# A change to a kernel

A Trainium2 kernel in Tile. Each change is traced through the code before it is run; then its result is given, and at the end why.

## The inputs

From the reference program:

~~~python
D_MODEL = 1024
BATCH = 1
SEQ = 128
DEPTH = 2
DEC_BATCH = 1
DEC_SEQ = 1024
PAST_LEN = 128
GRID_W = 64
HEAD_DIM = 64
N_ATT_HEADS = 4
ATT_WIDTH = N_ATT_HEADS * 2 * HEAD_DIM
N_FOURIER_GROUPS = 4
FOURIER_GROUP_DIM = 64
FOURIER_WIDTH = N_FOURIER_GROUPS * FOURIER_GROUP_DIM
N_GMLP_HEADS = 4
GMLP_HEAD_DIM = 64
GMLP_WIDTH = N_GMLP_HEADS * GMLP_HEAD_DIM
CHUNK = 128
MIX_WIDTH = ATT_WIDTH + FOURIER_WIDTH + GMLP_WIDTH
IN_WIDTH = 4 * ATT_WIDTH + 2 * FOURIER_WIDTH + 3 * GMLP_WIDTH
ROPE_THETA = 10000.0
DEEPNORM_ALPHA = (2.0 * DEPTH) ** 0.25
DEEPNORM_BETA = (8.0 * DEPTH) ** -0.25
LN_EPS = 1e-5
RMS_EPS = 1e-5
BLOCK_Q = 128
kernel_name = 'hybrid_diffattn_fnet_gmlp_flow_step'
_drawn_inputs = setup_inputs
def setup_inputs(seed: int = 0) -> dict:
    key = jax.random.key(seed)
    ks = jax.random.split(key, 20)
    f32 = jnp.float32
    def nrm(k, shape, s):
        return jax.random.normal(k, shape, f32) * s
    return {
        'x_prompt': nrm(ks[0], (BATCH, SEQ, D_MODEL), 1.0),
        'x_sample': nrm(ks[1], (DEC_BATCH, DEC_SEQ, D_MODEL), 1.0),
        'c': nrm(ks[2], (DEC_BATCH, D_MODEL), 1.0),
        'cache_k': nrm(ks[3], (DEC_BATCH, DEPTH, N_ATT_HEADS, PAST_LEN, 2 * HEAD_DIM), 1.0),
        'cache_v': nrm(ks[4], (DEC_BATCH, DEPTH, N_ATT_HEADS, PAST_LEN, 2 * HEAD_DIM), 1.0),
        'c_ctx': nrm(ks[5], (D_MODEL,), 1.0),
        'w_ada': nrm(ks[6], (DEPTH, D_MODEL, 3 * D_MODEL), D_MODEL ** -0.5),
        'b_ada': nrm(ks[7], (DEPTH, 3 * D_MODEL), 0.02),
        'w_in': nrm(ks[8], (DEPTH, D_MODEL, IN_WIDTH), D_MODEL ** -0.5),
        'w_out': nrm(ks[9], (DEPTH, MIX_WIDTH, D_MODEL), DEEPNORM_BETA * MIX_WIDTH ** -0.5),
        'lam_q1': nrm(ks[10], (DEPTH, HEAD_DIM), 0.1),
        'lam_k1': nrm(ks[11], (DEPTH, HEAD_DIM), 0.1),
        'lam_q2': nrm(ks[12], (DEPTH, HEAD_DIM), 0.1),
        'lam_k2': nrm(ks[13], (DEPTH, HEAD_DIM), 0.1),
        'subln_w': 1.0 + nrm(ks[14], (DEPTH, 2 * HEAD_DIM), 0.02),
        'fourier_w': nrm(ks[15], (DEPTH, N_FOURIER_GROUPS, FOURIER_GROUP_DIM, FOURIER_GROUP_DIM), FOURIER_GROUP_DIM ** -0.5),
        'gmlp_ws': nrm(ks[16], (DEPTH, N_GMLP_HEADS, CHUNK, CHUNK), CHUNK ** -0.5),
        'gmlp_bs': nrm(ks[17], (DEPTH, N_GMLP_HEADS, CHUNK), 0.02),
        'ln_g': 1.0 + nrm(ks[18], (DEPTH, D_MODEL), 0.02),
        'ln_b': nrm(ks[19], (DEPTH, D_MODEL), 0.02),
    }
def setup_inputs(seed=0):
    import zlib
    import numpy as np
    out = dict(_drawn_inputs(seed))
    spreads = {}
    factors = {'cache_k': 6.319,
     'cache_v': 5.984,
     'lam_q1': 8.0,
     'lam_k1': 8.0,
     'lam_q2': 5.034,
     'lam_k2': 4.164,
     'subln_w': 8.0,
     'gmlp_bs': 8.0}
    for name, (base, spread) in spreads.items():
        noise = np.random.default_rng([zlib.crc32(name.encode()), seed]).standard_normal(out[name].shape)
        drawn = base * np.exp(spread * noise) if base else spread * noise
        out[name] = __import__('jax').numpy.asarray(drawn.astype(out[name].dtype))
    for name, factor in factors.items():
        out[name] = (out[name] * factor).astype(out[name].dtype)
    return out
~~~

## The kernel

This version passes the check below.

~~~python
import math
from contextlib import ExitStack
import numpy as np
import concourse.bass as bass
import concourse.tile as tile
from concourse import mybir
from concourse._compat import with_exitstack
F32 = mybir.dt.float32
F32R = mybir.dt.float32r
AF = mybir.ActivationFunctionType
ALU = mybir.AluOpType
AX = mybir.AxisListType
D = 1024
L = 2
H = 4
SEQ_S = 1024
SEQ_P = 128
NT = 9
TOK = 1152
CH = 384
KT = 8
ALPHA = (2.0 * L) ** 0.25
LN_EPS = 1e-5
RMS_EPS = 1e-5
LAM_INIT = [0.8 - 0.6 * math.exp(-0.3 * l) for l in range(L)]
SWAP = [k ^ 16 for k in range(32)]
PACE = 2
EARLY, LATE = 200, 0
FILL = [1500, 1500, 1700, 3000]
U_Q, U_K, U_V, U_G, U_F, U_GF, U_U, U_VM, U_GM = 0, 4, 8, 12, 16, 18, 20, 22, 24
X_TAGS = {"wr": ("wraw", "woraw", "wada", "tabr", "mr", "ba"), "z": ("zz", "sh", "gt", "vT", "h32", "gmt", "gmg", "fot", "vs", "bd", "pqp", "ws", "kc", "vc", "Pp"), "Q": ("Q", "bdr", "wsr"),
          "sq": ("sq", "wft", "dftp", "msq", "bds")}
X_BUFS = {"wr": 2, "z": 3, "Q": 2, "sq": 3, "X": 2}
X_TAGS = {n: t for t, names in X_TAGS.items() for n in names}
def f(ap):
    return ap.bitcast(F32)
@with_exitstack
def backbone_step(ctx, tc, xs, xp, cT, w_ada, b_ada, w_in, w_out, ckT, cv, lamv, sub, wf, wsT, bsT,
                  ln_g, ln_b, cst, rope, dft, y_s, y_p, new_k, new_v):
    nc = tc.nc
    pe, dve, act, pool, sp = nc.tensor, nc.vector, nc.scalar, nc.gpsimd, nc.sync
    cp = ctx.enter_context(tc.tile_pool(name="cp", bufs=1))
    hp = ctx.enter_context(tc.tile_pool(name="hp", bufs=1))
    wp = ctx.enter_context(tc.tile_pool(name="wp", bufs=3))
    bp = ctx.enter_context(tc.tile_pool(name="bp", bufs=1))
    st = ctx.enter_context(tc.tile_pool(name="st", bufs=4))
    ps = ctx.enter_context(tc.tile_pool(name="ps", bufs=1, space=bass.MemoryType.PSUM))
    dr = ctx.enter_context(tc.tile_pool(name="dr", bufs=1, space=bass.MemoryType.DRAM))
    def psS(shape=(128, 3, 512), name="S"):
        return ps.tile(list(shape), F32, name=name, tag="S", bufs=2)
    def psM(shape=(128, 512), name="mm"):
        return ps.tile(list(shape), F32, name=name, tag="mm", bufs=2)
    def tW(shape, name="w", dt=F32R):
        return wp.tile(list(shape), dt, name=name, tag="W", bufs=3)
    def tX(shape, name="x", dt=F32):
        tag = X_TAGS.get(name, "X")
        return wp.tile(list(shape), dt, name=name, tag=tag, bufs=X_BUFS[tag])
    def tB(tag, shape, name, dt=F32R):
        return bp.tile(list(shape), dt, name=name, tag=tag, bufs=2)
    def tR(shape=(128, TOK), name="r", dt=F32):
        return bp.tile(list(shape), dt, name=name, tag="R", bufs=3)
    def tP(shape=(128, TOK), name="p", dt=F32):
        return bp.tile(list(shape), dt, name=name, tag="P", bufs=3)
    def tA(shape=(128, 2, NT, 256), name="a", dt=F32R):
        return bp.tile(list(shape), dt, name=name, tag="A", bufs=1)
    def small(shape, name, bufs=3, dt=F32):
        return st.tile(list(shape), dt, name=name, tag=name, bufs=bufs)
    cs = cp.tile([128, 256], F32, name="cs")
    sp.dma_start(cs, cst[:, 0:256])
    ident, onesm = cs[:, 0:128], cs[:, 128:256]
    rp = cp.tile([128, 2, SEQ_S], F32, name="rp")
    epsr = cp.tile([128, 1], F32, name="epsr")
    halfn = cp.tile([128, 1], F32, name="halfn")
    dve.memset(epsr, RMS_EPS)
    dve.memset(halfn, -0.5)
    sel2 = cp.tile([128, 2, 2], F32, name="sel2")
    dve.memset(sel2, 0.0)
    for c in range(2):
        dve.memset(sel2[:, c, c:c + 1], 1.0)
    csil = cp.tile([128, KT, 2], F32, name="csil")
    modT = [cp.tile([128, 2, KT, 2], F32, name=f"modT{l}") for l in range(L)]
    gate_d = dr.tile([L, 2, D], F32, name="gate_d")
    x1_d = [dr.tile([128, D], F32, name=f"x1_{t}") for t in range(NT)]
    mix_d = [dr.tile([128, NT, 6, 128], F32, name=f"mix_{l}") for l in range(L)]
    neglam = cp.tile([128, L], F32, name="neglam")
    subs = cp.tile([128, L], F32, name="subs")
    def silu_c():
        c_in = tX([128, KT * 2], "zz")
        sp.dma_start(c_in, cT)
        e = tX([128, KT * 2], "gt")
        t = act.activation(e, c_in, AF.Tanh, scale=0.5)
        with tc.issue_after(t.ins):
            act.preload_act_table_set("natural_log_exp_and_others")
        dve.tensor_scalar(e, e, 0.5, 0.5, op0=ALU.mult, op1=ALU.add)
        dve.tensor_tensor(csil.rearrange("p k c -> p (k c)"), c_in, e, op=ALU.mult)
    def small_consts():
        lt = tX([128, 512], "lamt")
        sp.dma_start(lt, lamv.partition_broadcast(128))
        pr = tX([128, 256], "lamp")
        dve.tensor_tensor(pr, lt[:, 0:256], lt[:, 256:512], op=ALU.mult)
        s = tX([128, 4], "gt")
        dve.tensor_reduce(s, pr.rearrange("p (a d) -> p a d", a=4), axis=AX.X, op=ALU.add)
        act.activation(s, s, AF.Exp)
        sb = tX([128, L], "zz")
        sp.dma_start(sb, sub)
        for l in range(L):
            dve.scalar_tensor_tensor(neglam[:, l:l + 1], s[:, L + l:L + l + 1], -LAM_INIT[l], s[:, l:l + 1],
                                     op0=ALU.add, op1=ALU.subtract)
            dve.tensor_scalar(subs[:, l:l + 1], sb[:, l:l + 1], -0.5 * (1.0 - LAM_INIT[l]), None, op0=ALU.mult)
    def mods_bias(l, part):
        ba = tX([2, D], "ba")
        sp.dma_start(ba, b_ada[l, part * D:(part + 1) * D].partition_broadcast(2))
        return ba
    def mods_finish(l, part, acc, ba):
        for n in range(2):
            dve.tensor_tensor(ba[:, n * 512:(n + 1) * 512], acc[n], ba[:, n * 512:(n + 1) * 512], op=ALU.add)
        if part == 2:
            sp.dma_start(gate_d[l], ba)
            return
        pt = psM((128, KT, 2), "modt")
        for kt in range(KT):
            pe.transpose(pt[:, kt, :], ba[:, kt * 128:(kt + 1) * 128], ident[0:2, 0:2])
        if part == 1:
            dve.tensor_scalar(modT[l][:, 1], pt, 1.0, None, op0=ALU.add)
        else:
            dve.tensor_copy(modT[l][:, 0], pt)
    def mods_first():
        ba = {part: mods_bias(0, part) for part in (1, 0)}
        acc = {1: [psM((2, 512), "macc") for _ in range(2)]}
        am = psS((2, 2, 512), "macc")
        acc[0] = [am[:, 0], am[:, 1]]
        x0 = []
        for part, tags in ((1, "AVV"), (0, "KKWW")):
            src, kt = {}, 0
            for tg in tags:
                n = 4 if tg == "A" else 2
                t = (tA((128, n, D), "wa", F32) if tg == "A" else tW((128, n, D), "wa", F32) if tg == "W"
                     else tB(tg, (128, n, D), "wa", F32))
                for i in range(0, n, 2):
                    k2 = kt + i
                    sp.dma_start(t[:, i:i + 2], w_ada[0, k2 * 128:(k2 + 2) * 128, part * D:(part + 1) * D]
                                 .rearrange("(k p) n -> p k n", p=128))
                    src[k2], src[k2 + 1] = t[:, i], t[:, i + 1]
                kt += n
            for kt in range(KT):
                for n in range(2):
                    pe.matmul(acc[part][n], lhsT=csil[:, kt, :], rhs=src[kt][:, n * 512:(n + 1) * 512],
                              start=kt == 0, stop=kt == KT - 1)
            mods_finish(0, part, acc[part], ba[part])
            if part == 1:
                x0 = [load_x0(t) for t in range(3)]
        return x0
    def mods(l, part):
        acc = [tX([128, D], "macc") for _ in range(2)]
        for kt in range(KT):
            w = tX([128, D], "wada")
            sp.dma_start(w, w_ada[l, kt * 128:(kt + 1) * 128, part * D:(part + 1) * D])
            for c in range(2):
                if kt == 0:
                    dve.tensor_scalar(acc[c], w, csil[:, kt, c:c + 1], None, op0=ALU.mult)
                else:
                    dve.scalar_tensor_tensor(acc[c], w, csil[:, kt, c:c + 1], acc[c], op0=ALU.mult, op1=ALU.add)
            yield 1000
        ba = mods_bias(l, part)
        mres = psS((2, 2, 512), "mres")
        for n in range(2):
            for c in range(2):
                pe.matmul(mres[:, n], lhsT=sel2[:, c], rhs=acc[c][:, n * 512:(n + 1) * 512], start=c == 0, stop=c == 1)
        mods_finish(l, part, [mres[:, n] for n in range(2)], ba)
        yield 1000
    def norm_stats(src):
        bs = small([128, 2, 6], "bns")
        for i in range(2):
            dve.bn_stats(bs[:, i], src[:, i * 512:(i + 1) * 512])
        mv = small([128, 2], "mv")
        dve.bn_aggr(mv, bs)
        rs = small([128, 2], "rs")
        dve.tensor_scalar(rs[:, 0:1], mv[:, 1:2], LN_EPS, None, op0=ALU.add)
        pool.tensor_tensor(rs[:, 1:2], rs[:, 0:1], halfn, op=ALU.pow)
        return mv[:, 0:1], rs[:, 1:2]
    def normalize(dst, src, on_act=False):
        mu, rstd = norm_stats(src)
        if on_act:
            nb = small([128, 1], "nb")
            dve.scalar_tensor_tensor(nb, mu, -1.0, rstd, op0=ALU.mult, op1=ALU.mult)
            act.activation(dst, src, AF.Identity, bias=nb, scale=rstd)
        else:
            dve.tensor_scalar(dst, src, mu, rstd, op0=ALU.subtract, op1=ALU.mult)
    def load_x0(t):
        xn = (tR if t % 2 else tP)((128, D), "x0")
        sp.dma_start(xn, xp if t == 8 else xs[t * 128:(t + 1) * 128])
        normalize(xn, xn)
        return xn
    Hc = {}
    def new_h():
        for c in range(3):
            Hc[c] = hp.tile([128, 2, KT, CH], F32R, name=f"H{c}", tag=f"H{c}", bufs=1)
    def make_h(l, t, xn):
        cnd = 1 if t == 8 else 0
        c, o = t // 3, (t % 3) * 128
        for half in range(2):
            ks = slice(half * 4, half * 4 + 4)
            h32 = tX([128, 4, 128], "h32")
            pt = psS((128, 4, 128), "xt")
            for j in range(4):
                kt = half * 4 + j
                pe.transpose(pt[:, j, :], xn[:, kt * 128:(kt + 1) * 128], ident)
            for j in range(4):
                kt = half * 4 + j
                sc, sh = modT[l][:, 1, kt, cnd:cnd + 1], modT[l][:, 0, kt, cnd:cnd + 1]
                if half == 0 or l:
                    act.activation(h32[:, j], pt[:, j], AF.Identity, bias=sh, scale=sc)
                else:
                    dve.tensor_scalar(h32[:, j], pt[:, j], sc, sh, op0=ALU.mult, op1=ALU.add)
            hi, lo = Hc[c][:, 0, ks, o:o + 128], Hc[c][:, 1, ks, o:o + 128]
            act.activation(hi, h32, AF.Copy)
            pool.tensor_tensor(lo, h32, f(hi), op=ALU.subtract)
    def load_unit(l, u, hi, lo, eng=pool):
        raw = tX([128, KT, 128], "wraw")
        sp.dma_start(raw, w_in[l, u].rearrange("p (k m) -> p k m", k=KT))
        act.activation(hi, raw, AF.Copy)
        eng.tensor_tensor(lo, raw, f(hi), op=ALU.subtract)
    def load_w128(l, u):
        w = tW([128, 2, KT, 128], "w128")
        load_unit(l, u, w[:, 0], w[:, 1])
        return w
    def load_w256(l, u):
        whi, wlo = tW([128, KT, 256], "whi"), tW([128, KT, 256], "wlo")
        for j in range(2):
            load_unit(l, u + j, whi[:, :, j * 128:(j + 1) * 128], wlo[:, :, j * 128:(j + 1) * 128], dve if j else pool)
        return whi, wlo
    def mm_dims(w, c, late=None):
        z = psM((128, CH), "z")
        n = 0
        for kt in range(KT):
            for a, b in ((0, 0), (0, 1), (1, 0)):
                pe.matmul(z, lhsT=w[:, a, kt, :], rhs=Hc[c][:, b, kt, :], start=n == 0, stop=n == 23)
                n += 1
            if kt == 3 and late:
                late()
            yield 486
        return z
    def mm_tok(w, ts):
        z = psM((128, len(ts), 256), "zt")
        for i, t in enumerate(ts):
            c, o = t // 3, (t % 3) * 128
            n = 0
            for kt in range(KT):
                for a in range(2):
                    pe.matmul(z[:, i, :], lhsT=Hc[c][:, a, kt, o:o + 128],
                              rhs=w[0][:, kt, :], start=n == 0, stop=False)
                    n += 1
                yield 218
            for kt in range(KT):
                pe.matmul(z[:, i, :], lhsT=Hc[c][:, 0, kt, o:o + 128],
                          rhs=w[1][:, kt, :], start=False, stop=kt == KT - 1)
                if kt % 2:
                    yield 218
        return z
    def silu_to(dst, z, tmp):
        act.activation(tmp, z, AF.Exp, scale=-1.0)
        act.activation(tmp, tmp, AF.Ln, bias=1.0)
        act.activation(tmp, tmp, AF.Exp, scale=-1.0)
        dve.tensor_tensor(dst, z, tmp, op=ALU.mult)
    def rotate(z, c, scale, dst, prompt):
        n = CH if c < 2 else 256
        zz = tX([128, CH], "zz")
        sh = tX([128, CH], "sh")
        act.activation(zz, z, AF.Copy, scale=scale)
        if c == 2:
            act.activation(prompt, zz[:, 256:384], AF.Copy)
        sl = slice(c * CH, c * CH + n)
        dve.stream_shuffle(sh[:, :n], zz[:, :n], mask=SWAP)
        pool.tensor_tensor(sh[:, :n], sh[:, :n], rp[:, 1, sl], op=ALU.mult)
        pool.tensor_tensor(zz[:, :n], zz[:, :n], rp[:, 0, sl], op=ALU.mult)
        dst = zz[:, :n] if dst is None else dst[:, sl]
        dve.tensor_tensor(dst, zz[:, :n], sh[:, :n], op=ALU.add)
        return dst
    def split_k(K, sl, src):
        for m, a, b in ((0, 0, 64), (1, 64, 0)):
            act.activation(K[a:a + 64, m, sl], src[a:a + 64], AF.Copy)
            pool.tensor_tensor(K[b:b + 64, m, sl], src[a:a + 64], f(K[a:a + 64, m, sl]), op=ALU.subtract)
    res = {}
    class KUnit:
        def __init__(self, l, h):
            self.u = (l, U_K + h)
            self.l, self.h = l, h
        def begin(self):
            K = self.K = tB("K", [128, 2, TOK], "K")
            kp = self.kp = small([128, 128], "kp", 2)
            kc = tX([128, 128], "kc")
            sp.dma_start(kc, ckT[self.l, self.h])
            split_k(K, slice(SEQ_S, TOK), kc)
            res["k", self.l, self.h] = K, kp
        def chunk(self, c, z):
            r = rotate(z, c, 1.0, None, self.kp)
            split_k(self.K, slice(c * CH, c * CH + r.shape[1]), r)
            if c == 2:
                sp.dma_start(new_k[self.l, self.h], self.kp)
    class QUnit:
        def __init__(self, l, h):
            self.u = (l, U_Q + h)
            self.key = ("q", l, h)
        def begin(self):
            self.r, self.p = tR(name="qr"), small([128, 128], "qp", 2)
            res[self.key] = self.r, self.p
        def chunk(self, c, z):
            rotate(z, c, 0.125, self.r, self.p)
    class VUnit:
        def __init__(self, l, h):
            self.u = (l, U_V + h)
            self.l, self.h = l, h
        def begin(self):
            V = self.V = tB("V", [128, 2, NT, 128], "V")
            self.vp = small([128, 128], "vp", 2)
            vc = tX([128, 128], "vc")
            sp.dma_start(vc, cv[self.l, self.h])
            act.activation(V[:, 0, 8], vc, AF.Copy)
            pool.tensor_tensor(V[:, 1, 8], vc, f(V[:, 0, 8]), op=ALU.subtract)
            res["v", self.l, self.h] = V, self.vp
        def chunk(self, c, z):
            vT = tX([128, CH], "vT")
            act.activation(vT, z, AF.Copy)
            return lambda: self.turn(c, vT)
        def turn(self, c, vT):
            V = self.V
            pt = psM((128, 3, 128), "vt")
            for j in range(3):
                pe.transpose(pt[:, j], vT[:, j * 128:(j + 1) * 128], ident)
            n = 3 if c < 2 else 2
            sl = slice(3 * c, 3 * c + n)
            act.activation(V[:, 0, sl], pt[:, :n], AF.Copy)
            if c == 2:
                act.activation(self.vp, pt[:, 2], AF.Copy)
                sp.dma_start(new_v[self.l, self.h], self.vp)
            dve.tensor_tensor(V[:, 1, sl], pt[:, :n], f(V[:, 0, sl]), op=ALU.subtract)
    class GUnit:
        def __init__(self, l, u, key):
            self.u = (l, u)
            self.key = key
        def begin(self):
            self.gs = res[self.key] = tR(name="gs")
        def chunk(self, c, z):
            silu_to(self.gs[:, c * CH:(c + 1) * CH], z, tX([128, CH], "gt"))
    finished = set()
    class Units:
        def __init__(self, units):
            self.units, self.w, self.loaded = units, {}, 0
        def load_to(self, i):
            while self.loaded <= min(i, len(self.units) - 1):
                self.w[self.loaded] = load_w128(*self.units[self.loaded].u)
                self.loaded += 1
        def gen(self, which, together=False):
            late = None
            for g in ([which] if together else [[i] for i in which]):
                self.load_to(g[-1])
                for i in g:
                    self.units[i].begin()
                for c in range(3):
                    for i in g:
                        z = yield from mm_dims(self.w[i], c, late)
                        with tc.high_priority(offset=LATE):
                            late = self.units[i].chunk(c, z)
                        if c == 0 and i == g[0]:
                            self.load_to(g[-1] + 1)
                        yield 0
                for i in g:
                    del self.w[i]
                    finished.add(self.units[i].u)
            if late:
                late()
    class Stream:
        def __init__(self, *gens):
            self.gens, self.debt = list(gens), 0.0
        def fill(self, ns):
            self.debt += ns
            while self.gens and self.debt > 0:
                try:
                    self.debt -= next(self.gens[0])
                except StopIteration:
                    self.gens.pop(0)
            if not self.gens:
                self.debt = 0.0
        def until(self, *units):
            while self.gens and not finished.issuperset(units):
                self.debt = 0.0
                self.fill(1)
        def drain(self):
            self.fill(float("inf"))
            self.debt = 0.0
    def softmax_diff(l, p1, p2, zz, name):
        rz = small([128, 2], "rz")
        dve.reciprocal(rz, zz)
        pool.tensor_scalar(p2, p2, rz[:, 1:2], neglam[:, l:l + 1], op0=ALU.mult, op1=ALU.mult)
        dve.scalar_tensor_tensor(p1, p1, rz[:, 0:1], p2, op0=ALU.mult, op1=ALU.add)
    def square_o(o, n):
        sq = tX([128, 256], "sq")
        act.activation(sq[:, :n], o, AF.Square)
        return sq
    def finish_o(l, o, ms, sq, n, gs, sl):
        pe.matmul(ms, lhsT=onesm, rhs=sq[:, :n], start=True, stop=True)
        dve.scalar_tensor_tensor(gs[:, sl], o, subs[:, l:l + 1], gs[:, sl], op0=ALU.mult, op1=ALU.mult)
        m = tX([128, 256], "msq")[:, :n]
        act.activation(m, ms, AF.Identity, bias=epsr)
        act.activation(sq[:, :n], m, AF.Ln)
        act.activation(sq[:, :n], sq[:, :n], AF.Exp, scale=-0.5)
        pool.tensor_tensor(m, m, sq[:, :n], op=ALU.mult)
        pool.tensor_tensor(m, m, sq[:, :n], op=ALU.mult)
        pool.tensor_tensor(gs[:, sl], gs[:, sl], sq[:, :n], op=ALU.mult)
        dve.scalar_tensor_tensor(gs[:, sl], m, 3.0, gs[:, sl], op0=ALU.subtract, op1=ALU.mult)
    class Head:
        def __init__(self, l, h):
            self.l, self.h = l, h
            (self.K, self.kp), (self.qr, self.qp) = (res.pop((n, l, h)) for n in "kq")
        def begin_values(self):
            (self.V, self.vp), self.gs = (res.pop((n, self.l, self.h)) for n in "vg")
        def pack(self, p):
            qr, qs = self.qr, slice(p * 256, p * 256 + 256)
            Q = self.Q = tX([128, 3, 256], "Q", F32R)
            act.activation(Q[0:64, 0], qr[0:64, qs], AF.Copy)
            act.activation(Q[64:128, 0], qr[0:64, qs], AF.Copy)
            act.activation(Q[64:128, 1], qr[64:128, qs], AF.Copy)
            act.activation(Q[0:64, 1], qr[64:128, qs], AF.Copy)
            pool.tensor_tensor(Q[0:64, 2], qr[0:64, qs], f(Q[0:64, 0]), op=ALU.subtract)
            pool.tensor_tensor(Q[64:128, 2], qr[64:128, qs], f(Q[64:128, 1]), op=ALU.subtract)
            return Q
        def score(self, Q, i, m, zz):
            S, K = psS(), self.K
            ql = slice((i % 2) * 128, (i % 2) * 128 + 128)
            r = slice(64 * m, 64 * m + 64)
            for n in range(3):
                pe.matmul(S[:, n, :CH], lhsT=Q[:, m, ql], rhs=K[:, m, n * CH:(n + 1) * CH],
                          start=True, stop=False)
                pe.matmul(S[:, n, :CH], lhsT=Q[r, 2, ql], rhs=K[r, m, n * CH:(n + 1) * CH],
                          start=False, stop=True)
            nm = small([128, 1], "nm", 4)
            dve.tensor_reduce(nm, S[:, :, :CH], axis=AX.XY, op=ALU.max, negate=True)
            P = tP(name="P")
            act.activation(P.rearrange("p (c k) -> p c k", c=3), S[:, :, :CH], AF.Exp, bias=nm,
                           accum_out=zz[:, m:m + 1])
            return P
        def transpose(self, i, a):
            if i % 2 == 0:
                self.A = tA()
            T = psS((128, 3, 4, 128), "T")
            ql = slice((i % 2) * 128, (i % 2) * 128 + 128)
            for kt in range(NT):
                pe.transpose(T[:, kt // 3, kt % 3, :], a[:, kt * 128:(kt + 1) * 128], ident)
            hi = self.A[:, 0, :, ql].rearrange("p (c k) q -> p c k q", c=3)
            lo = self.A[:, 1, :, ql].rearrange("p (c k) q -> p c k q", c=3)
            act.activation(hi, T[:, :, 0:3], AF.Copy)
            dve.tensor_tensor(lo, T[:, :, 0:3], f(hi), op=ALU.subtract)
        def values(self, p):
            pv = psS((128, 2, 256), "pv")
            for kt in range(NT):
                for e, (a, b) in enumerate(((0, 0), (0, 1), (1, 0))):
                    pe.matmul(pv[:, 0, :], lhsT=self.V[:, a, kt, :], rhs=self.A[:, b, kt, :],
                              start=kt == 0 and e == 0, stop=kt == 8 and e == 2)
            sq = square_o(pv[:, 0], 256)
            return lambda: finish_o(self.l, pv[:, 0], pv[:, 1], sq, 256, self.gs, slice(p * 256, (p + 1) * 256))
        def store(self):
            sp.dma_start(mix_d[self.l][:, :, self.h, :], self.gs.rearrange("p (t k) -> p t k", t=NT))
        def prompt(self):
            l = self.l
            nm = small([128, 2], "nmp", 2)
            zz = small([128, 2], "zzp", 2)
            P = tX([128, 2, 128], "Pp")
            for m in range(2):
                S = psM((128, 128), "sp")
                r = slice(64 * m, 64 * m + 64)
                pe.matmul(S, lhsT=self.qp[r, :], rhs=self.kp[r, :], start=True, stop=True)
                dve.tensor_reduce(nm[:, m:m + 1], S, axis=AX.X, op=ALU.max, negate=True)
                act.activation(P[:, m], S, AF.Exp, bias=nm[:, m:m + 1], accum_out=zz[:, m:m + 1])
                yield 0.5 * PACE
            softmax_diff(l, P[:, 0], P[:, 1], zz, "p")
            yield 0.5 * PACE
            pt = psM((128, 128), "atp")
            pe.transpose(pt, P[:, 0], ident)
            aT = self.qp
            act.activation(aT, pt, AF.Copy)
            yield 0.5 * PACE
            pv = psM((128, 2, 128), "pvp")
            pe.matmul(pv[:, 0], lhsT=self.vp, rhs=aT, start=True, stop=True)
            sq = square_o(pv[:, 0], 128)
            yield 0.5 * PACE
            finish_o(l, pv[:, 0], pv[:, 1], sq, 128, self.gs, slice(SEQ_S, TOK))
    STEPS = 28
    def attention(l, fill):
        hd = Qn = None
        turn = None
        done = None
        side = Stream()
        for n in range(8 * H + 2):
            h, i = min(n // 8, H - 1), n % 8
            if n < 8 * H:
                if i == 0:
                    fill.until((l, U_K + h), (l, U_Q + h), (l, U_V + h))
                    hd = Head(l, h)
                    Qn = hd.pack(0)
                if i % 2 == 0:
                    Q = Qn
                zz = small([128, 2], "zz2", 4)
                with tc.high_priority(offset=EARLY):
                    p1 = hd.score(Q, i, 0, zz)
                with tc.high_priority(offset=EARLY):
                    side.fill(1)
                yield h
                with tc.high_priority(offset=EARLY):
                    p2 = hd.score(Q, i, 1, zz)
                if i % 2 == 0 and i < 6:
                    Qn = hd.pack(i // 2 + 1)
                with tc.high_priority(offset=EARLY):
                    side.fill(1)
                yield h
            if done:
                if done[1] == 0:
                    fill.until((l, U_G + done[0].h))
                    done[0].begin_values()
                with tc.high_priority(offset=EARLY):
                    finish = done[0].values(done[1])
                with tc.high_priority(offset=EARLY):
                    side.fill(1)
                yield h
                with tc.high_priority(offset=EARLY):
                    finish()
                if done[1] == 0:
                    side.gens.append(done[0].prompt())
                if done[1] == 3:
                    with tc.high_priority(offset=EARLY):
                        side.drain()
                    done[0].store()
                done = None
            if turn:
                th, ti, ta = turn
                with tc.high_priority(offset=EARLY):
                    th.transpose(ti, ta)
                if ti % 2 == 1:
                    done = th, ti // 2
                turn = None
                with tc.high_priority(offset=EARLY):
                    side.fill(1)
                yield h
            if n < 8 * H:
                with tc.high_priority(offset=EARLY):
                    softmax_diff(l, p1, p2, zz, "s")
                turn = hd, i, p1
    TG = [[0, 1], [2, 3], [4, 5], [6, 7], [8]]
    def local_u(l):
        ug = res["u", l] = tB("V", [128, NT, 256], "ug", F32)
        w = load_w256(l, U_U)
        for ts in TG:
            z = yield from mm_tok(w, ts)
            act.activation(ug[:, ts[0]:ts[-1] + 1], z, AF.Copy)
        w = load_w256(l, U_GM)
        for ts in TG:
            z = yield from mm_tok(w, ts)
            t = tX([128, 2, 256], "gmt")[:, :len(ts)]
            g = tX([128, 2, 256], "gmg")[:, :len(ts)]
            silu_to(g, z, t)
            sl = ug[:, ts[0]:ts[-1] + 1]
            pool.tensor_tensor(sl, sl, g, op=ALU.mult)
    def local_vm(l):
        vm = res["vm", l] = tB("K", [128, NT, 256], "vm", F32)
        w = load_w256(l, U_VM)
        for ts in TG:
            z = yield from mm_tok(w, ts)
            n = len(ts) * H
            v = vm[:, ts[0]:ts[-1] + 1]
            act.activation(v, z, AF.Copy)
            mv = small([128, 2 * H, 2], "mvv", 2)
            rs = small([128, 2 * H], "rsv", 2)
            for i in range(n):
                b6 = small([128, 6], "b6", 4)
                dve.bn_stats(b6, v[:, i // H, (i % H) * 64:(i % H) * 64 + 64])
                dve.bn_aggr(mv[:, i], b6)
            dve.tensor_scalar(rs[:, :n], mv[:, :n, 1], LN_EPS, None, op0=ALU.add)
            pool.tensor_tensor(rs[:, :n], rs[:, :n], halfn.to_broadcast([128, n]), op=ALU.pow)
            yield 0
            for i in range(n):
                sl = v[:, i // H, (i % H) * 64:(i % H) * 64 + 64]
                dve.tensor_scalar(sl, sl, mv[:, i, 0:1], rs[:, i:i + 1], op0=ALU.subtract, op1=ALU.mult)
    def local_f(l):
        ff = [tX((128, 4, 256), "ff") for _ in range(2)]
        fp = small([128, 1, 256], "fp", 1)
        res["f", l] = ff, fp
        w = load_w256(l, U_F)
        for ts in TG:
            z = yield from mm_tok(w, ts)
            t = ts[0] % 4
            act.activation(fp if ts[0] == 8 else ff[ts[0] // 4][:, t:t + 2], z, AF.Copy)
    def local_gmlp(l):
        ug, vm = (res.pop((n, l)) for n in ("u", "vm"))
        bs = small([128, H], "bs", 1)
        sp.dma_start(bs, bsT[l])
        vr = tA((128, 2, NT, 256), "vr")
        for j in range(2):
            cj = slice(j * 128, (j + 1) * 128)
            ws = tX([128, 2, 128], "ws")
            sp.dma_start(ws, wsT[l, :, 2 * j:2 * j + 2])
            wsr = tX([128, 2, 2, 128], "wsr", F32R)
            split(wsr[:, 0], wsr[:, 1], ws)
            split(vr[:, 0, :, cj], vr[:, 1, :, cj], vm[:, :, cj], dve if j else pool)
            mg = tP((128, NT, 128), "mg")
            for hh in range(2):
                h = 2 * j + hh
                ch = slice(h * 64, (h + 1) * 64)
                for t0, t1 in ((0, 5), (5, 9)):
                    s = psS((128, t1 - t0, 64), "sg")
                    for n, (a, b) in enumerate(((0, 0), (0, 1), (1, 0))):
                        pe.matmul(s, lhsT=wsr[:, a, hh, :], rhs=vr[:, b, t0:t1, ch], start=n == 0, stop=n == 2)
                    dve.scalar_tensor_tensor(mg[:, t0:t1, hh * 64:(hh + 1) * 64], s, bs[:, h:h + 1],
                                             ug[:, t0:t1, ch], op0=ALU.add, op1=ALU.mult)
                    yield 400
            mt = tP((128, NT, 128), "mt")
            pt = psS((128, 3, 4, 128), "mtt")
            for t in range(NT):
                pe.transpose(pt[:, t // 3, t % 3], mg[:, t], ident)
            act.activation(mt.rearrange("p (a t) k -> p a t k", a=3), pt[:, :, 0:3], AF.Copy)
            sp.dma_start(mix_d[l][:, :, 4 + j, :], mt)
            yield 1000
    def split(hi, lo, src, eng=None):
        act.activation(hi, src, AF.Copy)
        (eng or pool).tensor_tensor(lo, src, f(hi), op=ALU.subtract)
    def fourier_weights(l, j):
        wt = tX([128, 64], "wft")
        sp.dma_start(wt, wf[l, j])
        bd = tX([128, 2, 128], "bd")
        pool.memset(bd, 0.0)
        pw = psS((128, 2, 64), "pw")
        bds = tX([128, 2, 128], "bds")
        sp.dma_start(bds, cst[:, 256:512].rearrange("p (q k) -> p q k", q=2))
        for q in range(2):
            pe.matmul(pw[:, q], lhsT=bds[:, q], rhs=wt, start=True, stop=True)
        for g in range(2):
            r = slice(64 * g, 64 * g + 64)
            dve.tensor_copy(bd[r, :, 64 * g:64 * g + 64], pw[r])
        bdr = tX([128, 2, 2, 128], "bdr", F32R)
        split(bdr[:, 0], bdr[:, 1], bd)
        return bdr
    def fourier_tables(l, eo, tab):
        for hf in range(2):
            raw = tX((128, 2, 512), "tabr")
            sp.dma_start(raw, dft[eo, hf].rearrange("p (a n) -> p a n", a=2))
            sl = slice(2 * hf, 2 * hf + 2)
            split(tab[0][:, sl], tab[1][:, sl], raw, dve if hf else pool)
    PASSES = ((0, 0), (0, 1), (1, 0))
    def local_fourier(l):
        gsf = [res.pop(("gf", l, j)) for j in range(2)]
        ff, fp = res.pop(("f", l))
        tab = {1: (tB("K", [128, 4, 512], "tabk"), tB("V", [128, 4, 512], "tabv"))}
        fourier_tables(l, 1, tab[1])
        yield 0
        bdr, fo = [], []
        for j in range(2):
            cj = slice(j * 128, (j + 1) * 128)
            w = tW((128, 4, 4, 128), "fo")
            fo.append(w)
            for eo, op in ((1, ALU.subtract), (0, ALU.add)):
                t = tX((128, 4, 128), "fot")
                dve.tensor_tensor(t, ff[0][:, :, cj], ff[1][:, :, cj], op=op)
                split(w[:, 2 * eo], w[:, 2 * eo + 1], t)
            yield 0
        ta = tA((128, 2, 4, 512), "taba")
        tab[0] = ta[:, 0], ta[:, 1]
        fourier_tables(l, 0, tab[0])
        dftp = tX((128, 256), "dftp")
        sp.dma_start(dftp, cst[:, 512:768])
        for j in range(2):
            cj = slice(j * 128, (j + 1) * 128)
            bdr = fourier_weights(l, j)
            w = fo[j]
            PQ = tW((128, 2, 2, 2, 256), "PQ")
            F = res["F", l, j] = tR(name="F")
            sp_ = psS((128, 256), "dftp")
            pe.matmul(sp_, lhsT=fp[:, 0, cj], rhs=dftp, start=True, stop=True)
            pq = tX((128, 2, 256), "pqp", F32R)
            act.activation(pq[:, 0], sp_, AF.Copy)
            dve.tensor_tensor(pq[:, 1], sp_, f(pq[:, 0]), op=ALU.subtract)
            yield 500
            e512 = small([128, 2, 2], "e512", 2, F32R)
            for eo in (1, 0):
                s = psM((128, 2, 256), "dft")
                n = 0
                for lt in range(4):
                    for a, b in PASSES:
                        pe.matmul(s, lhsT=w[:, 2 * eo + a, lt, :], rhs=tab[eo][b][:, lt, :],
                                  start=n == 0, stop=n == 11)
                        n += 1
                    yield 650
                act.activation(PQ[:, 0, :, eo, :], s, AF.Copy)
                dve.tensor_tensor(PQ[:, 1, :, eo, :], s, f(PQ[:, 0, :, eo, :]), op=ALU.subtract)
            for b in range(2):
                dve.tensor_copy(e512[:, b], f(PQ[:, b, 1, 0, 0:1]).to_broadcast([128, 2]))
                dve.memset(f(PQ[:, b, 1, 0, 0:1]), 0.0)
            uv = psS((128, 3, 512), "uv")
            for n, (a, b) in enumerate(PASSES):
                pe.matmul(uv[:, 2, 128:130], lhsT=bdr[:, a, 0], rhs=e512[:, b], start=n == 0, stop=n == 2)
            for q in range(2):
                for n, (a, b) in enumerate(PASSES):
                    pe.matmul(uv[:, q], lhsT=bdr[:, a, q], rhs=PQ[:, b, q], start=n == 0, stop=n == 2)
            n = 0
            for q in range(2):
                for a, b in PASSES:
                    pe.matmul(uv[:, 2, 0:128], lhsT=bdr[:, a, q], rhs=pq[:, b, q * 128:(q + 1) * 128],
                              start=n == 0, stop=n == 5)
                    n += 1
            yield 2500
            U = uv[:, 0].rearrange("p (e k) -> p e k", e=2)
            vs = tX((128, 2, 256), "vs")
            act.activation(vs, uv[:, 1].rearrange("p (e k) -> p e k", e=2), AF.Copy)
            act.activation(F[:, 512:513], uv[:, 2, 128:129], AF.Copy)
            act.activation(F[:, SEQ_S:], uv[:, 2, 0:128], AF.Copy)
            dve.tensor_tensor(F[:, 0:512].rearrange("p (k e) -> p e k", e=2), U, vs, op=ALU.add)
            dve.tensor_tensor(F[:, 1022:513:-2], U[:, 0, 1:], vs[:, 0, 1:], op=ALU.subtract)
            dve.tensor_tensor(F[:, 1023:512:-2], U[:, 1], vs[:, 1], op=ALU.subtract)
            (pool if j == 0 else dve).tensor_tensor(F, F, gsf[j], op=ALU.mult)
    def load_w_out(l):
        wo = {}
        def load(kt, hi, lo):
            raw = tX((128, D), "woraw")
            sp.dma_start(raw, w_out[l, kt * 128:(kt + 1) * 128, :])
            split(hi, lo, raw, dve if kt % 2 else pool)
            wo[kt] = hi, lo
        for kt, tg in ((0, "V"), (1, "K")):
            t = tB(tg, [128, 2, D], "wob")
            load(kt, t[:, 0], t[:, 1])
            yield 0
        yield "proj"
        h2 = hp.tile([128, 6, D], F32R, name="wo2", tag="H2", bufs=1)
        for i, kt in enumerate((2, 3, 6)):
            load(kt, h2[:, 2 * i], h2[:, 2 * i + 1])
            yield 0
        yield "fourier"
        t = tB("V", [128, 2, D], "wob")
        load(7, t[:, 0], t[:, 1])
        ta = tA((128, 4, D), "woa")
        for i, kt in enumerate((4, 5)):
            load(kt, ta[:, 2 * i], ta[:, 2 * i + 1])
        return wo
    MIX = (0, 1, 2, 3, 6, 7, 4, 5)
    def out_proj(l, wo):
        gate = tR((128, D), "gate")
        ln = tB("K", [128, 2, D], "ln", F32)
        lng, lnb = ln[:, 0], ln[:, 1]
        sp.dma_start(gate, gate_d[l, 1:2, :].partition_broadcast(128))
        sp.dma_start(lng, ln_g[l:l + 1].partition_broadcast(128))
        sp.dma_start(lnb, ln_b[l:l + 1].partition_broadcast(128))
        F = [res.pop(("F", l, j)) for j in range(2)]
        if l + 1 < L:
            new_h()
        for t in (8, 0, 1, 2, 3, 4, 5, 6, 7):
            mr = tX((128, 6, 128), "mr")
            sp.dma_start(mr, mix_d[l][:, t])
            x = tP((128, D), "xr")
            sp.dma_start(x, x1_d[t] if l else (xp if t == 8 else xs[t * 128:(t + 1) * 128]))
            mx = tW((128, 2, KT, 128), "mx")
            split(mx[:, 0, 0:6], mx[:, 1, 0:6], mr, dve if t == 8 else pool)
            for j in range(2):
                split(mx[:, 0, 6 + j], mx[:, 1, 6 + j], F[j][:, t * 128:(t + 1) * 128])
            r = tX((128, D), "rr")
            for n in range(2):
                z = psM((128, 512), "y")
                ns = slice(n * 512, (n + 1) * 512)
                i = 0
                for k, kt in enumerate(MIX):
                    for a, b in PASSES:
                        pe.matmul(z, lhsT=mx[:, a, k, :], rhs=wo[kt][b][:, ns], start=i == 0, stop=i == 23)
                        i += 1
                dve.tensor_tensor(r[:, ns], z, gate[:, ns], op=ALU.mult)
                dve.scalar_tensor_tensor(r[:, ns], x[:, ns], ALPHA, r[:, ns], op0=ALU.mult, op1=ALU.add)
            if t == 8:
                sp.dma_start(gate, gate_d[l, 0:1, :].partition_broadcast(128))
            normalize(r, r, on_act=True)
            pool.tensor_tensor(r, r, lng, op=ALU.mult)
            dve.tensor_tensor(r, r, lnb, op=ALU.add)
            if l + 1 < L:
                sp.dma_start(x1_d[t], r)
                normalize(x, r, on_act=True)
                make_h(l + 1, t, x)
            else:
                sp.dma_start(y_p if t == 8 else y_s[t * 128:(t + 1) * 128], r)
    silu_c()
    new_h()
    x0 = mods_first()
    for t in range(NT):
        make_h(0, t, x0[t] if t < 3 else load_x0(t))
        if t == 2:
            small_consts()
            sp.dma_start(rp, rope)
    for l in range(L):
        units = []
        for h in range(H):
            units += [KUnit(l, h), VUnit(l, h), QUnit(l, h), GUnit(l, U_G + h, ("g", l, h))]
        proj = Units(units)
        fill = Stream(proj.gen(range(0, 3), together=True), proj.gen(range(3, 4 * H)),
                      local_vm(l), local_u(l), local_f(l))
        extra = [mods(l, 2)] + ([mods(l + 1, 0), mods(l + 1, 1)] if l + 1 < L else [])
        extra = Stream(*extra)
        with tc.manual_schedule(engines={mybir.EngineType.PE}):
            for h in attention(l, fill):
                fill.fill(FILL[h])
                extra.fill(300)
        extra.drain()
        fill.drain()
        wo = load_w_out(l)
        post = Stream(local_gmlp(l))
        fill.gens.append(Units([GUnit(l, U_GF + j, ("gf", l, j)) for j in range(2)]).gen(range(2)))
        fill.fill(1000)
        four = None
        while fill.gens:
            post.fill(700)
            fill.fill(1500)
        post.drain()
        four = Stream(local_fourier(l))
        four.drain()
        try:
            while True:
                next(wo)
        except StopIteration as e:
            wo = e.value
        out_proj(l, wo)
def _constants():
    g = np.arange
    cst = np.zeros((128, 768), np.float32)
    cst[:, 0:128] = np.eye(128)
    cst[:, 128:256] = 1.0 / 128
    a = 2 * np.pi * (np.outer(g(64), g(64)) % 64) / 64
    for i in range(2):
        s = slice(64 * i, 64 * i + 64)
        cst[s, 256 + 64 * i:320 + 64 * i] = np.cos(a)
        cst[s, 384 + 64 * i:448 + 64 * i] = -np.sin(a)
    a = 2 * np.pi * (np.outer(g(128), g(128)) % 128) / 128
    cst[:, 512:640] = np.cos(a) / math.sqrt(128 * 64)
    cst[:, 640:768] = np.sin(a) / math.sqrt(128 * 64)
    inv = (np.float32(10000.0) ** (-g(16, dtype=np.float32) / np.float32(16))).astype(np.float32)
    tok = g(SEQ_S)
    rope = np.zeros((128, 2, SEQ_S), np.float32)
    for p in range(128):
        ax, half, fr = (p % 64) // 32, (p % 32) // 16, p % 16
        pos = (tok // 64 if ax == 0 else tok % 64).astype(np.float32)
        ang = (pos * inv[fr]).astype(np.float32).astype(np.float64)
        rope[p, 0] = np.cos(ang)
        rope[p, 1] = np.sin(ang) * (1 if half else -1)
    l = g(512)[:, None]
    dft = np.zeros((2, 512, 512), np.float64)
    for eo in range(2):
        k = (2 * g(256) + eo)[None, :]
        a = 2 * np.pi * ((l * k) % 1024) / 1024
        dft[eo, :, :256] = np.cos(a) / 256
        dft[eo, :, 256:] = np.sin(a) / 256
    dft[0, :, 256] = np.where(g(512) % 2, -1.0, 1.0) / 256
    dft = dft.astype(np.float32)
    d = dft.reshape(2, 2, 2, 128, 512).transpose(0, 1, 3, 2, 4).reshape(2, 2, 128, 1024)
    return cst, rope, d
def kernel(**inputs):
    import concourse.bacc as bacc
    from concourse.bass_utils import run_bass_kernel_spmd
    a = {k: np.asarray(v) for k, v in inputs.items()}
    cst, rope, dft = _constants()
    arrays = {
        "xs": a["x_sample"][0],
        "xp": a["x_prompt"][0],
        "cT": np.stack([a["c"][0], a["c_ctx"]], -1).reshape(KT, 128, 2).transpose(1, 0, 2).reshape(128, 16),
        "w_ada": a["w_ada"],
        "b_ada": a["b_ada"].reshape(L, 1, 3 * D)[:, 0],
        "w_in": a["w_in"].reshape(L, KT, 128, 26, 128).transpose(0, 3, 2, 1, 4).reshape(L, 26, 128, 1024),
        "w_out": a["w_out"],
        "ckT": a["cache_k"][0].transpose(0, 1, 3, 2),
        "cv": a["cache_v"][0],
        "lamv": np.concatenate([a[n].reshape(-1) for n in ("lam_q1", "lam_q2", "lam_k1", "lam_k2")]).reshape(1, 512),
        "sub": a["subln_w"].T,
        "wf": a["fourier_w"].reshape(L, 2, 128, 64),
        "wsT": a["gmlp_ws"].transpose(0, 3, 1, 2),
        "bsT": a["gmlp_bs"].transpose(0, 2, 1),
        "ln_g": a["ln_g"],
        "ln_b": a["ln_b"],
        "cst": cst,
        "rope": rope,
        "dft": dft,
    }
    outs = {"y_s": (SEQ_S, D), "y_p": (SEQ_P, D), "new_k": (L, H, 128, SEQ_P), "new_v": (L, H, SEQ_P, 128)}
    arrays = {f"in_{k}_dram": np.ascontiguousarray(v) for k, v in arrays.items()}
    nc = bacc.Bacc("TRN2", target_bir_lowering=False, num_devices=1, dynamic_dma_scratch_size=1024)
    args = [nc.dram_tensor(k, v.shape, mybir.dt.from_np(v.dtype), kind="ExternalInput").ap()
            for k, v in arrays.items()]
    args += [nc.dram_tensor(f"out_{k}_dram", s, F32, kind="ExternalOutput").ap() for k, s in outs.items()]
    with tile.TileContext(nc, schedule_with_timeline_sim=True) as tc:
        backbone_step(tc, *args)
    r = run_bass_kernel_spmd(nc, [arrays], core_ids=[0]).results[0]
    o = {k: r[f"out_{k}_dram"] for k in outs}
    return (o["y_p"][None], o["y_s"][None], o["new_k"].transpose(0, 1, 3, 2)[None], o["new_v"][None])
~~~

## The check

Each version is built for the chip and then run in the instruction-level simulator with its race detector on. The run must end, and the outputs must be finite and agree with the reference within bounds. A version can fail by a data race, a semaphore race, a deadlock, NaN or inf, wrong values, a read of memory that it has not written, or a refusal by the build. The simulator fills memory that was never written with NaN and refuses most reads of bytes that still belong to an earlier tile. Tile gives a tile its slot at its first write; tiles of one tag take their slots in the order in which the code first writes them, while other ready work may be reordered; a deadlock over slots is found when the kernel is built.

## Change 1, to the kernel above

~~~diff
--- before.py
+++ after.py
@@ -28,7 +28,7 @@
 EARLY, LATE = 200, 0
 FILL = [1500, 1500, 1700, 3000]
 U_Q, U_K, U_V, U_G, U_F, U_GF, U_U, U_VM, U_GM = 0, 4, 8, 12, 16, 18, 20, 22, 24
-X_TAGS = {"wr": ("wraw", "woraw", "wada", "tabr", "mr", "ba"), "z": ("zz", "sh", "gt", "vT", "h32", "gmt", "gmg", "fot", "vs", "bd", "pqp", "ws", "kc", "vc", "Pp"), "Q": ("Q", "bdr", "wsr"),
+X_TAGS = {"wr": ("wraw", "woraw", "wada", "tabr", "mr", "ba"), "z": ("zz", "sh", "gt", "vT", "gmt", "gmg", "fot", "vs", "bd", "pqp", "ws", "kc", "vc", "Pp"), "Q": ("Q", "bdr", "wsr", "h32"),
           "sq": ("sq", "wft", "dftp", "msq", "bds")}
 X_BUFS = {"wr": 2, "z": 3, "Q": 2, "sq": 3, "X": 2}
 X_TAGS = {n: t for t, names in X_TAGS.items() for n in names}
~~~

### Trace

1. One hunk, one line: in `X_TAGS`, the name `h32` leaves tag "z" and joins "Q" beside `Q`, `bdr`, `wsr`. `X_BUFS` stays: "z" has 3 slots, "Q" has 2. No shape, index, bank or instruction changes. Only `make_h` allocates `h32`, as `tX([128, 4, 128], "h32")`.

2. Does space grow? `h32` is 4·128·4 = 2048 B per partition. "Q" is sized by `Q` at 3·256·4 = 3072 B, and "z" keeps 2048 B from `gmt`, `fot`, `vs`. Both tags keep their size; closed.

3. Does dtype or operand legality change? `h32` stays F32 and keeps its SBUF space and engines; a slot is only bytes, and each tile has its own dtype from `wp.tile(list(shape), dt, ...)`. Nothing changes.

4. First use, `make_h(0, t, ...)` for t = 0..8. Each half writes `h32` from `pt` on ACT or DVE, then `act.activation(hi, h32, AF.Copy)` and `pool.tensor_tensor(lo, h32, f(hi), ...)` read it. `hi` and `lo` lie in `Hc[c]` of the first `new_h()`, whose H0, H1, H2 slots are empty. Two slots rotate, t=0 half 0, t=0 half 1, t=1 half 0 and so on, each freed by its `lo`. The first `Q` of layer 0 follows all 18. No block here.

5. Attention, gMLP and Fourier of layer 0 make no `h32`. `Q`, `wsr` and `bdr` are all allocated before `out_proj(0, wo)` and their readers do not depend on it, so "Q" has two free slots by then.

6. Second use, `out_proj` at l = 0, order `for t in (8, 0, 1, 2, 3, 4, 5, 6, 7)`. For t = 8, c = 8 // 3 = 2, so `hi` and `lo` go to `Hc[2]`, tag H2, `bufs=1`. That slot belongs to `h2 = hp.tile([128, 6, D], F32R, name="wo2", tag="H2", bufs=1)`, which holds weights kt 2, 3, 6. The line `rhs=wo[kt][b][:, ns]` reads those for every t. So H2 frees only after the matmuls of t = 7, and both `h32` tiles of t = 8 stay unread until then.

7. Can the rest reach the matmuls of t = 7 meanwhile? Writing `h32` needs only `pt` and `modT[1]`, and tag order makes t = 8 first, so its two halves take both "Q" slots. Then t = 0 goes to H0 but its `h32` has no slot.
   - Its two `pt` tiles take the two "S" slots (`psS`, bufs 2) and wait to be read.
   - t = 1: the first transposes find no "S" slot, so its `x` stays in tag "P".
   - t = 2 and t = 3 leave their `x` there too; `tP` has 3 slots, all now held.

8. Continue. t = 4: `x = tP(...)` gets no slot. Its matmuls run and `dve.tensor_tensor(r[:, ns], z, gate[:, ns], ...)` can write `r`, but `dve.scalar_tensor_tensor(r[:, ns], x[:, ns], ...)` needs `x`. So `r` (name `rr`, tag "X", 2 slots) is held. t = 5 holds the second "X" slot. t = 6: two `z` tiles fill the two "mm" slots, and `r` has no slot, so neither `z` is evacuated. t = 7: `z = psM((128, 512), "y")` has no slot.

9. Is there a way round? The first writes within tags "P", "X", "mm", "S" follow code order, so t = 7 cannot overtake. Tags "wr" (`mr`) and "W" (`mx`) free once split or multiplied and do not help. No other reader releases t = 8's `h32`: both its readers write H2. The cycle closes: H2 → matmuls of t = 7 → "mm" → "X" → "P" → "S" → `h32` → H2.

10. Does the earlier tag avoid it? With 3 slots in "z", t = 8 pins two, and the third passes t = 0..5, whose targets are H0 and H1. At t = 6, half 0 pins the third slot; the waiting `pt` tile of t = 6 half 1 then holds one "S" slot. But the `y` matmuls of t = 7 need none of those, so wo2 is released. The third slot was thus essential, and no count disagrees with the passing code.

11. Races or stale data? Tile orders slot reuse from tracked accesses, and every `h32` element is written by the four j writes before the read. Layer 1's `out_proj` makes no `h32`, since `l + 1 < L` is false. Nothing else arises.

12. Ranking: the only fault is the slot cycle at `out_proj(0)`, independent of schedule because it rests on slot counts and in-tag order. The forecast is that slot assignment stalls there, at build time, as a deadlock.

Verdict before the run: it deadlocks (chance of passing: 3 in 100).

### Result

The version deadlocked.

~~~text
DeadlockException: Deadlock detected!
Tile K_7278 (needed by I-7282, InstActivation from kernel.py::281) is waiting for a slot of tag 'K' (without tag= or offset=, a tile's tag is its name) of pool 'bp' (bufs=2); all of that tag's slots are held by ln_6218, wob_6185.
Tile V_7286 (needed by I-7290, InstActivation from kernel.py::318) is waiting for a slot of tag 'V' (without tag= or offset=, a tile's tag is its name) of pool 'bp' (bufs=2); all of that tag's slots are held by wob_6180, wob_6203.
Tile H2_6224 (needed by I-6327, InstActivation from kernel.py::216) is waiting for a slot of tag 'H2' (without tag= or offset=, a tile's tag is its name) of pool 'hp' (bufs=1); all of that tag's slots are held by wo2_6190.
Tile h32_6432 (needed by I-6438, InstActivation from kernel.py::212) is waiting for a slot of tag 'Q' of pool 'wp' (bufs=2); all of that tag's slots are held by h32_6317, h32_6329.
Tile xr_6803 (needed by I-6804, InstDMACopy from kernel.py::755) is waiting for a slot of tag 'P' of pool 'bp' (bufs=3); all of that tag's slots are held by xr_6458, xr_6573, xr_6688.
Tile xt_6548 (needed by I-6549, InstMatmult from kernel.py::207) is waiting for a slot of tag 'S' of pool 'ps' (bufs=2); all of that tag's slots are held by xt_6433, xt_6445.
Tile rr_7042 (needed by I-7068, InstTensorTensor from kernel.py::769) is waiting for a slot of tag 'X' of pool 'wp' (bufs=2); all of that tag's slots are held by rr_6812, rr_6927.
Tile y_7158 (needed by I-7159, InstMatmult from kernel.py::767) is waiting for a slot of tag 'mm' of pool 'ps' (bufs=2); all of that tag's slots are held by y_7043, y_7070.
Tile w128_7273 (needed by I-7276, InstActivation from kernel.py::221) is waiting for a slot of tag 'W' of pool 'wp' (bufs=3); all of that tag's slots are held by mx_7150, w128_7263, w128_7268.
Tile wada_7642 (needed by I-7643, InstDMACopy from kernel.py::157) is waiting for a slot of tag 'wr' of pool 'wp' (bufs=2); all of that tag's slots are held by wraw_7274, wraw_7331.
[cut]
~~~

## Trying a fix

Steps 6 to 9 found this: H2_6224 waits for wo2_6190, h32_6432 for h32_6317 and h32_6329, and y_7158 for two y tiles. The message is cut. A repair must keep "Q" clear until only H2 tokens remain; moving t = 8 last does so without space.

~~~diff
--- before.py
+++ after.py
@@ -743,5 +743,5 @@
         ln = tB("K", [128, 2, D], "ln", F32)
         lng, lnb = ln[:, 0], ln[:, 1]
-        sp.dma_start(gate, gate_d[l, 1:2, :].partition_broadcast(128))
+        sp.dma_start(gate, gate_d[l, 0:1, :].partition_broadcast(128))
         sp.dma_start(lng, ln_g[l:l + 1].partition_broadcast(128))
         sp.dma_start(lnb, ln_b[l:l + 1].partition_broadcast(128))
@@ -749,5 +749,5 @@
         if l + 1 < L:
             new_h()
-        for t in (8, 0, 1, 2, 3, 4, 5, 6, 7):
+        for t in range(NT):
             mr = tX((128, 6, 128), "mr")
             sp.dma_start(mr, mix_d[l][:, t])
@@ -769,6 +769,6 @@
                 dve.tensor_tensor(r[:, ns], z, gate[:, ns], op=ALU.mult)
                 dve.scalar_tensor_tensor(r[:, ns], x[:, ns], ALPHA, r[:, ns], op0=ALU.mult, op1=ALU.add)
-            if t == 8:
-                sp.dma_start(gate, gate_d[l, 0:1, :].partition_broadcast(128))
+            if t == 7:
+                sp.dma_start(gate, gate_d[l, 1:2, :].partition_broadcast(128))
             normalize(r, r, on_act=True)
             pool.tensor_tensor(r, r, lng, op=ALU.mult)
~~~

Tokens 0 to 5 write H0 and H1, so "Q" rotates. t = 6 then pins both "Q" slots and t = 7's two `xt` tiles fill "S", but `x` of 6 and 7 are released, so t = 8's `y` matmuls run and free wo2. The gate row must follow the order: row 0 through t = 7, then row 1; tracked accesses order the reload. No space is added. The remaining risk is an unforeseen scheduling block at the layer boundary. Chance of passing: 90 in 100.

The patched version passed the check.

The run confirms that the order 0 to 8 builds and gives right values with `h32` in "Q"; it was not run on a chip. The patch cures the fault for the check. "A repair must keep "Q" clear" is too strong: by the count of step 10, a third slot would also break the cycle, though no run shows that it fits. Given up is the early start of t = 8, in layer 1 too, where no `h32` is made; `dve if t == 8 else pool` now concerns the last tile.

## Why change 1 failed

The deciding rule is over slots: within a tag, first writes keep code order, so a tile whose readers wait for a single-slot tag holds its own slot against all later ones. It rests on the slot counts in the code and on how Tile gives slots. Before the change the third "z" slot carried t = 0 to 5 past the two tiles that t = 8 pins. The waits on "K", "V", "W" and "wr" come from later tiles and are consequences.

On a chip. The build stops while the instructions are being ordered, so no program exists and nothing reaches a chip.

The trace in hindsight. Steps 6 to 9 decided it, and they hold: step 6 found both `h32` of t = 8 waiting on H2, and steps 7 and 8 carried the blockage on to t = 7. The result settles that other ready work does not get round the cycle, and the patched version that the order of the tiles is enough to break it with two slots in "Q". Step 10, on why three slots sufficed, agrees with the passing kernel, though its slot order was not shown by a run. None of these steps rested on left-out lines.

To carry over. When a tile name moves to a tag with fewer slots, find every place where its readers write into a tag whose slots are all still held by tiles that later loop trips read, and check that the remaining slots let those trips through.
